# A change to a kernel

A Trainium2 kernel in raw Bass. Each change is traced through the code before it is run; then its result is given, and at the end why.

## The inputs

From the reference program:

~~~python
D_MODEL = 1024
BATCH = 1
SEQ = 1024
DEPTH = 2
CHUNK = 64
Q_BLOCK = 128
RMS_EPS = 1e-6
N_BUCKETS = 32
MAX_DISTANCE = 128
A_HEADS = 4
A_HEAD_DIM = 64
A_V_DIM = 2 * A_HEAD_DIM
A_WIDTH = A_HEADS * A_V_DIM
B_HEADS = 8
B_HEAD_DIM = 64
B_WIDTH = B_HEADS * B_HEAD_DIM
IDX_HEADS = 8
IDX_DIM = 64
TOPK_MAX = 256
BIAS_HEADS = A_HEADS + B_HEADS
L0_WIDTH = A_WIDTH + B_WIDTH
L0_SIZES = (A_HEADS * 2 * A_HEAD_DIM, A_HEADS * 2 * A_HEAD_DIM, A_WIDTH,
            B_WIDTH, B_HEAD_DIM, B_HEAD_DIM,
            IDX_HEADS * IDX_DIM, IDX_DIM, IDX_HEADS,
            L0_WIDTH)
L0_COLS = sum(L0_SIZES)
C_HEADS = 16
C_NOPE = 64
C_ROPE = 32
C_V = 64
Q_LORA = 384
KV_LORA = 256
C_WIDTH = C_HEADS * C_V
ROPE_THETA = 10000.0
L1_SIZES = (Q_LORA, KV_LORA, C_ROPE, C_WIDTH)
L1_COLS = sum(L1_SIZES)
N_EVEN = (DEPTH + 1) // 2
N_ODD = DEPTH // 2
DEPTH_2 = 1
HEAD_DIM = 64
MIX_WIDTH = D_MODEL
ATTN_WIDTH = MIX_WIDTH // 2
FOURIER_WIDTH = MIX_WIDTH - ATTN_WIDTH
Q_PER_KV = 4
def setup_inputs(seed=0):
    out = dict(first_inputs(seed))
    for name, value in second_inputs(seed + 1).items():
        if name != "x":
            out[name + "_2"] = value
    return out
def setup_inputs(seed=0):
    import zlib
    import numpy as np
    out = dict(_drawn_inputs(seed))
    spreads = {}
    factors = {'e_norm': 3.543,
     'e_lam_k1': 5.14,
     'e_lam_q2': 5.408,
     'e_subln': 7.591,
     'o_norm': 8.0,
     'o_q_norm': 8.0,
     'o_kv_norm': 8.0,
     'final_norm': 2.769,
     'rel_bias_2': 4.604,
     'b_ada_2': 3.554,
     'norm_mix_g_2': 8.0,
     'norm_ffn_g_2': 8.0,
     'b_fourier_2': 8.0,
     'q_norm_g_2': 8.0,
     'k_norm_g_2': 8.0,
     'sink_2': 8.0}
    for name, (base, spread) in spreads.items():
        noise = np.random.default_rng([zlib.crc32(name.encode()), seed]).standard_normal(out[name].shape)
        drawn = base * np.exp(spread * noise) if base else spread * noise
        out[name] = __import__('jax').numpy.asarray(drawn.astype(out[name].dtype))
    for name, factor in factors.items():
        out[name] = (out[name] * factor).astype(out[name].dtype)
    return out
~~~

## The kernel

This version passes the check below. Parts that the changes do not touch are left out, as marked.

~~~python
import math
from contextlib import ExitStack
import numpy as np
import concourse.bass as bass
from concourse import mybir
F32 = mybir.dt.float32
F32R = mybir.dt.float32r
I32 = mybir.dt.int32
U32 = mybir.dt.uint32
ALU = mybir.AluOpType
ACT = mybir.ActivationFunctionType
AX = mybir.AxisListType
P = 128
SEQ = 1024
D = 1024
NB = SEQ // P
KD = D // P
EPS = 1e-6
# ... lines 19 to 22 left out
A_HEADS, A_DIM, A_V = 4, 64, 128
B_HEADS, B_DIM = 8, 64
LAM_INIT = 0.8 - 0.6 * math.exp(-0.3 * 0)
C_HEADS, C_NOPE, C_ROPE, C_V = 16, 64, 32, 64
C_DIM = C_NOPE + C_ROPE
Q_LORA, KV_LORA = 384, 256
W_HEADS, W_KV, W_DIM = 8, 2, 64
EXPERTS, CAP, FF = 16, 128, 1024
REL_LEN, REL_ZERO = 512, 255
class Core:
    def __init__(self, nc, ctx):
        self.nc, self.ctx = nc, ctx
        self.scope = ctx
        self.taken = []
    def sb(self, name, shape, dtype=F32):
        return self.scope.enter_context(self.nc.sbuf_tensor(name, shape, dtype))
    def sem(self, name):
        self.taken.append(self.nc.alloc_semaphore(name=name))
        return self.taken[-1]
    def clear_semaphores(self):
        self.nc.clear_and_free_semaphores(self.taken)
        self.nc.all_engine_barrier()
        self.taken = []
# ... lines 46 to 51 left out
        self.sem, self.n, self.eng = core.sem(name), 0, None
# ... lines 53 to 58 left out
def rows(ap):
    return ap.rearrange("(k p) n -> p k n", p=P)
# ... lines 61 to 70 left out
        self.dot, self.ex, self.ready = k.sem("tb_dot"), k.sem("tb_exp"), k.sem("tb_rows")
        self.link = Chain(k, "tb_chain")
# ... lines 73 to 83 left out
        nc, ps = self.nc, self.t.ps
# ... lines 85 to 88 left out
        nc, link, ps, rows_ = self.nc, self.link, self.t.ps, self.t.bias_rows
        link.eng = e
# ... lines 91 to 95 left out
        nc, link = self.nc, self.link
# ... lines 97 to 106 left out
        nc, link, neg = self.nc, self.link, self.t.neglam
# ... lines 108 to 112 left out
    def __init__(self, k, tag, t, src, gain, hT, ndim=D, keep=None, mod=None, copy_d=None, pre_gain=None, banks=range(4), xbuf=None,
                 split=None, junk=None, whole=None):
        self.nc, self.t, self.src, self.gain, self.hT, self.ndim = k.nc, t, src, gain, hT, ndim
        self.mod, self.copy_d, self.pre_gain, self.keep, self.banks = mod, copy_d, pre_gain, keep, banks
        self.kc = ndim // P
        per = min(4, self.kc)
# ... lines 119 to 127 left out
        self.junk = k.sb(f"{tag}_junk", [P, ndim])[:] if junk is None else junk
        self.gcol = k.sb(f"{tag}_g", [P, self.kc])
        self.eps = k.sb(f"{tag}_eps", [P, 1])
        self.stat = k.sb(f"{tag}_stat", [P, 3, 2 * NB])
        self.g_in, self.eps_set = k.sem(f"{tag}_gin"), k.sem(f"{tag}_eps")
        self.squares = k.sem(f"{tag}_sq")
        self.root = k.sem(f"{tag}_root")
        self.scaled = k.sem(f"{tag}_scaled")
        self.turned, self.moved = k.sem(f"{tag}_turned"), k.sem(f"{tag}_moved")
        self.out = k.sems(f"{tag}_out", self.BUFS) if copy_d is not None else None
        self.link = Chain(k, f"{tag}_chain")
        self.n_roots = 0
        self.split, self.done, self.per = split, self.moved, self.NG
# ... lines 141 to 161 left out
        last = b - self.BUFS
# ... lines 163 to 170 left out
    def store(self, e):
        for b in range(NB):
            e.wait_ge(self.scaled if self.pre_gain is None else self.pre_done, b + 1)
            e.dma_start(self.copy_d[b * P:(b + 1) * P, :], self.X(b)).then_inc(self.out[b % self.BUFS], 16)
        for i in range(self.BUFS):
            e.wait_ge(self.out[i], 16 * len(range(i, NB, self.BUFS)))
# ... lines 177 to 183 left out
        self.nc.scalar.activation(self.junk, self.X(b), ACT.Square, accum_out=self.stat[:, 0, col]).then_inc(self.squares, 1)
# ... lines 185 to 196 left out
        for _ in self.dve_steps(e):
            pass
    def dve_steps(self, e):
        nc, link, t, stat = self.nc, self.link, self.t, self.stat
        link.eng = e
# ... lines 202 to 259 left out
        k.scope = scope
        norm = Norm(k, *args)
        block = scope.enter_context(k.nc.Block())
        @block.sync
        def _(e):
            norm.load_gains(e)
            if norm.keep is None:
                for b in range(NB):
                    norm.load(e, b)
        @block.gpsimd
        def _(e):
            if norm.copy_d is not None:
                norm.store(e)
        @block.scalar
        def _(e):
            for b in range(NB):
                norm.act(e, b)
        @block.vector
        def _(e):
            norm.dve(e)
        @block.tensor
        def _(e):
            for b in range(NB):
                norm.pe(e, b)
# ... lines 284 to 293 left out
    def __init__(self, k, tag, t, hT, kc, strips, wbuf, banks, norm=None, sequence=None):
        self.k, self.t, self.hT, self.kc, self.strips, self.w, self.banks = k, t, hT, kc, strips, wbuf, banks
        self.norm = norm
        self.w_in = k.sems(f"{tag}_win", len(wbuf))
        self.made = k.sem(f"{tag}_made")
        self.put = k.sem(f"{tag}_put")
        self.sequence = sequence or [(i, j) for i, s in enumerate(strips) for j in range(s.groups)]
        self.turn = {item: g for g, item in enumerate(self.sequence)}
# ... lines 302 to 315 left out
    def sp(self, e, after=()):
# ... lines 317 to 342 left out
        nc, hT = self.k.nc, self.hT
        s, w, g = self.strips[i], self.w[self.slot[i]], self.turn[i, j]
        bank = self.banks[g % len(self.banks)]
# ... lines 346 to 385 left out
        high = [k.sb(f"{tag}_wh{i}", [P, KD, n], F32R) for i, n in enumerate(wide)]
        Projection.__init__(self, k, tag, t, None, KD, strips, high, banks, norm)
        self.raw, self.high_at = raw, high_at
# ... lines 389 to 391 left out
        n, (_, ap) = self.strips[i].n, self.strips[i].loads[0]
# ... lines 393 to 427 left out
        bank = self.banks[g % len(self.banks)]
# ... lines 429 to 445 left out
def put_T(nc, dst, c0=0):
# ... lines 447 to 450 left out
def put_K(nc, dst, c0=0, c1=None):
# ... lines 452 to 469 left out
        self.ready = k.sem(f"{tag}_gready")
        self.stored = k.sems(f"{tag}_gst", 2)
# ... lines 472 to 493 left out
    def __init__(self, block, maps, values, chunk=None, joined=False, out=None, after=None):
        self.block, self.maps, self.values, self.chunk, self.joined = block, maps, values, chunk, joined
        self.out, self.after = out, after
# ... lines 497 to 502 left out
        self.n, self.bank, self.engine, self.moved, self.slot, self.used = n, 4 + n % 2, engine, moved, slot, used
class PairAttention:
    def __init__(self, k, tag, t, pairs, scale, tiled, lhs_out, w_out, w_in, gate_in, add_end, q_ready=None, mover=None,
                 gate=None, aside=None, heads=0, gain=None, gained=None, tiles={}):
        self.k, self.t, self.pairs, self.scale, self.tiled = k, t, pairs, scale, tiled
        self.lhs_out, self.w_out, self.w_in, self.gate_in, self.add_end = lhs_out, w_out, w_in, gate_in, add_end
        self.q_ready, self.gate, self.aside, self.heads, self.gain, self.gained = q_ready, gate, aside, heads, gain, gained
        self.per = len(pairs) // NB
        self.order = [pairs[i * self.per].block for i in range(NB)]
        mover = mover or (lambda side: "act")
        sb, sem = k.sb, k.sem
# ... lines 514 to 517 left out
        self.stat = sb(f"{tag}_stat", [P, 6, 8])
# ... lines 519 to 521 left out
        self.ready, self.turned, self.inverse = sem(f"{tag}_ready"), sem(f"{tag}_turned"), sem(f"{tag}_inverse")
# ... lines 523 to 526 left out
        self.made, self.y_half, self.y_done = sem(f"{tag}_out_made"), sem(f"{tag}_y_half"), sem(f"{tag}_y_done")
        self.y_stored = k.sems(f"{tag}_y_stored", 2)
# ... lines 529 to 531 left out
        self.link = Chain(k, f"{tag}_dve_chain")
# ... lines 533 to 565 left out
        n, at = divmod(u, self.per)
# ... lines 567 to 573 left out
        for u, side in heads:
# ... lines 575 to 581 left out
        for c, side, u in sorted(todo):
# ... lines 583 to 590 left out
        for side in pair.sides:
# ... lines 592 to 685 left out
    def move(self, e, engine, u, g):
        pair = self.pairs[u]
        n = pair.groups[g][1] * P
        for side in pair.sides:
# ... lines 690 to 695 left out
            dst, src = self.pT[x.slot][:, 0:n], self.t.ps[:, x.bank, 0:n]
# ... lines 697 to 700 left out
    def act_exp(self, e, u, side):
# ... lines 702 to 704 left out
        if u >= 2:
            e.wait_ge(self.turned, self.turned_by[u - 2])
        if m.sink is not None:
            nc.scalar.activation(self.stat[:, 4, s], m.sink, ACT.Exp, bias=self.stat[:, 1, s])
        nc.scalar.activation(self.p[2 * (u % 2) + side][:, 0:pair.width], self.S(u, side)[:, 0:pair.width], ACT.Exp,
                             bias=self.stat[:, 1, s], scale=self.scale,
                             accum_out=self.stat[:, 2, s]).then_inc(self.exped, 1)
    def act_y(self, e, pieces):
        nc, t = self.k.nc, self.t
        for n, h, c in pieces:
# ... lines 715 to 723 stand in the diff
                self.act_exp(e, nxt, 0)
            if cur:
# ... lines 726 to 733 left out
    def dve_top(self, e, u, side):
        nc, link, st, pair = self.k.nc, self.link, self.stat, self.pairs[u]
# ... lines 736 to 739 left out
        def add_max(c, tile):
            part = S[:, c:c + tile.shape[1]]
# ... lines 742 to 765 left out
        nc, link, st, pair = self.k.nc, self.link, self.stat, self.pairs[u]
# ... lines 767 to 781 left out
        both = slice(2 * u % 8, 2 * u % 8 + 2)
# ... lines 783 to 804 left out
        dst, r = self.mixT[n % 2][:, pair.chunk, :], self.scale_out[:]
# ... lines 806 to 811 left out
        self.link.eng = e
# ... lines 813 to 826 left out
    def load_gate(self, e, n, half, gateT_d):
        if n:
            if half == 0 and self.heads:
                e.wait_ge(self.moved["dve"], self.turns[self.per * (n - 1) + self.heads + 2, "mix"].moved)
            else:
                e.wait_ge(self.mixed, self.per * (n - 1) + self.per // 2 * (half + 1))
        c = slice(half * KD // 2, (half + 1) * KD // 2)
# ... lines 834 to 845 stand in the diff
def offset_bias(tensor_ap, heads, first, n):
    return bass.AP(tensor_ap.tensor, heads[0] * P * REL_LEN + REL_ZERO - first,
# ... lines 848 to 855 left out
def layer0(k, a, t):
    with ExitStack() as persist:
        k.scope = persist
# ... lines 859 to 866 left out
        bias = k.sb("l0_bias", [P, A_HEADS + B_HEADS, 2 * P])
# ... lines 868 to 874 left out
    k.scope = scope
# ... lines 876 to 901 left out
    logits, cut, used = k.sem("l0_logits"), k.sem("l0_relu"), k.sem("l0_relu_used")
    b_in, rel_out = k.sem("l0_bias_in"), k.sems("l0_rel_out", 2)
    link = Chain(k, "l0_dve")
# ... lines 905 to 908 left out
    first = [(KI, 1), (QI, 4), (QI, 5), (QI, 6), (QI, 7), (WI, 1)]
# ... lines 910 to 913 left out
    made = chosen = 0
# ... lines 915 to 927 left out
        block = s.enter_context(nc.Block())
# ... lines 929 to 948 left out
        def _(e):
            e.wait_ge(tables.ready, 2)
            e.wait_ge(pr.made, pr.turn[KA, 0] + 1)
            e.dma_start(t.rel1_d, t.bias_rows[0:12, :].unsqueeze(1).broadcast_to([12, P, REL_LEN])).then_inc(rel_out[0], 16)
            e.dma_start(t.rel2_d, t.bias_rows[32:40, :].unsqueeze(1).broadcast_to([8, P, REL_LEN])).then_inc(rel_out[1], 16)
            gate.pool(e)
            e.wait_ge(b_in, 16)
            nc.gpsimd.memset(bias[0:CHUNK, :, P + CHUNK:2 * P], NEG)
            e.wait_ge(rel_out[1], 16)
# ... lines 958 to 1050 left out
        k.scope = scope
        wo = k.sb("l0_wo", [P, KD, D])
        xb = [k.sb(f"l0_xb{i}", [P, D]) for i in range(2)]
# ... lines 1054 to 1057 left out
        w_in, gain_in = k.sem("l0_wo_in"), k.sem("l0_subln_in")
# ... lines 1059 to 1079 left out
            def link(ins):
                nonlocal ops
                ops += 1
                ins.then_inc(done, 1)
                e.wait_ge(done, ops)
# ... lines 1085 to 1109 left out
        def add_end(e, n, y):
            e.wait_ge(x_in[n % 2], 16 * (n // 2 + 1))
            return nc.gpsimd.tensor_tensor(y[:], y[:], xb[n % 2][:], ALU.add)
# ... lines 1113 to 1133 left out
        def _(e):
            at.pe(e)
        @block.scalar
        def _(e):
            at.act(e)
        @block.vector
        def _(e):
            at.dve(e)
        @block.gpsimd
        def _(e):
            e.wait_ge(gain_in, 16)
            nc.gpsimd.tensor_scalar(subln[:], subln[:], 1.0 - LAM_INIT, None, ALU.mult).then_inc(gained, 1)
            for n in range(NB):
                norm_a(e, n)
                if n:
                    at.pool(e, n - 1)
            at.pool(e, NB - 1)
# ... lines 1151 to 1191 left out
        def _(e):
            nq.load_gains(e)
            nkv.load_gains(e)
            pr.sp(e, (1, 5))
            for c in range(KV_LORA // P):
                e.wait_ge(pr.lows, 2 * G1 + c + 1)
                for i in range(2):
                    e.dma_start(wkv[c][:, i, :].rearrange("p (h n) -> p h n", n=C_NOPE),
                                a["o_w_ukv"][0][c * P:(c + 1) * P, :].rearrange("p (h i n) -> p i h n", i=2, n=C_NOPE)[:, i]).then_inc(wkv_in, 16)
        @block.vector
        def _(e):
            for b in norm.dve_steps(e):
                if b == 1:
                    pr.dve_low(e, 0)
                if b == 5:
                    pr.dve_low(e, 1)
            pr.dve_low(e, G0)
            for b in nq.dve_steps(e):
                if b == 1:
                    pr.dve_low(e, G1)
            nkv.dve(e)
        @block.gpsimd
        def _(e):
            gate.pool(e)
        @block.tensor
        def _(e):
            for item in pr.order():
                if len(item) == 1:
                    norm.pe(e, item[0])
                else:
                    pr.pe_group(e, *item)
                    if item[0] == G0 and item[1]:
                        nq.pe(e, item[1] - 1)
                    elif item == (G1, 0):
                        nq.pe(e, NB - 1)
                    elif item[0] == G1:
                        nkv.pe(e, item[1] - 1)
            nkv.pe(e, NB - 1)
# ... lines 1230 to 1266 left out
        def _(e):
            e.dma_start(cos[:], a["c_cos"].rearrange("(b p) n -> p b n", p=P)).then_inc(rope_in, 16)
            e.dma_start(sin[:], a["c_sin"].rearrange("(b p) n -> p b n", p=P)).then_inc(rope_in, 16)
            e.dma_start(wq[:], rows(a["o_w_uq"][0])).then_inc(wq_in, 16)
            for b in range(NB):
                e.wait_ge(qmoved, 4 * (b + 1))
                e.dma_start(t.qT_d[b], qT[b % 2][:].rearrange("p h n -> p (h n)")).then_inc(stored[b % 2], 16)
            for i in range(2):
                e.wait_ge(stored[i], 16 * (NB // 2))
# ... lines 1276 to 1438 left out
def layer1_attend(k, a, t, kT, v, room, room1, room2, room3, room4):
    nc = k.nc
    with ExitStack() as scope:
# ... lines 1442 to 1467 left out
        def add_end(e, n, y):
            if n == 0:
                e.wait_ge(w_in, 16)
            e.wait_ge(x_in[n % 2], 16 * (n // 2 + 1))
            return nc.gpsimd.tensor_tensor(y[:], y[:], xb[n % 2][:], ALU.add)
# ... lines 1473 to 1503 left out
        def _(e):
            at.pe(e)
        @block.scalar
        def _(e):
            ada.act(e)
            at.act(e)
        @block.vector
        def _(e):
            at.dve(e)
            ada.dve(e)
        @block.gpsimd
        def _(e):
            ada.start(e)
            first = [ada.steps * sum(b + 5 for b in order[:n]) // sum(b + 5 for b in order) for n in range(NB + 1)]
            for n in range(NB):
                for i in range(first[n], first[n + 1]):
                    ada.step(e, i)
                if n:
                    at.pool(e, n - 1)
            at.pool(e, NB - 1)
class ModulationRows:
    NM = 6 * KD
    def __init__(self, k, t):
        self.nc, self.t = k.nc, t
        self.m_row = k.sb("mod_rows", [self.NM, P])
        self.turned, self.moved, self.out = (k.sem(f"mod_{n}") for n in ("turned", "moved", "out"))
    def pe(self):
        self.nc.tensor.transpose(self.t.ps[0:self.NM, 7, 0:P], self.t.mod[:], self.t.ident[:]).then_inc(self.turned, 1)
    def act(self, e):
        e.wait_ge(self.turned, 1)
        self.nc.scalar.activation(self.m_row[:], self.t.ps[0:self.NM, 7, 0:P], ACT.Copy).then_inc(self.moved, 1)
    def store(self, e):
        e.wait_ge(self.moved, 1)
# ... lines 1537 to 1548 stand in the diff
            hT = [k.sb(f"m_hT{part}", [P, KD, SEQ], F32R) for part in "hl"]
            raw = [k.sb(f"m_raw{i}", [P, KD // 2, 512]) for i in range(2)]
            norm = Norm(k, "nm", t, t.x2_d, a["norm_mix_g_2_col"], None, D, None,
                        (t.mod[:, KD:2 * KD], t.mod[:, 0:KD]), t.x3_d, a["final_norm"], split=hT, junk=ufT[:, 0, :],
                        whole=[ufT[:, i, :].rearrange("p (c n) -> p c n", n=P) for i in (1, 2)])
# ... lines 1554 to 1567 left out
            def _(e):
                pr.sp(e, (1, 5))
            @block.vector
            def _(e):
                for b in norm.dve_steps(e):
                    if b == 2:
                        pr.dve_low(e, 0)
                    if b == 6:
                        pr.dve_low(e, 1)
                pr.dve_low(e, 2)
            @block.gpsimd
            def _(e):
                total.store(e)
                norm.store(e)
                total.stored(e)
            @block.tensor
            def _(e):
                total.pe()
                e.wait_ge(total.moved, 1)
                pr.pe(e)
            @block.scalar
            def _(e):
                total.act(e)
                pr.act(e)
        k.scope = persist
        yfT = k.sb("m_yfT", [P, 4, SEQ])
# ... lines 1594 to 1600 stand in the diff
    QUARTER = SEQ // 4
    order = [2 * j + b for b in range(2) for j in range(4)]
    with ExitStack() as scope:
# ... lines 1604 to 1614 left out
        seq_in, small = k.sems("f_seq_in", 2), k.sem("f_small_in")
# ... lines 1616 to 1619 left out
        summed, mean, root, normed, turned, moved = (k.sem(f"f_{n}") for n in ("summed", "mean", "root", "normed", "turned", "moved"))
# ... lines 1621 to 1623 left out
        def _(e):
            e.dma_start(chan[:], a["c_chan"]).then_inc(small, 16)
            e.dma_start(wf[:].rearrange("c (g d) -> c g d", d=64), a["w_fourier_2"][0].rearrange("g c d -> c g d")).then_inc(small, 16)
            e.dma_start(bcol[:], a["b_fourier_2_col"]).then_inc(small, 16)
            for i in range(2):
                for g, n in ((gq, "q_norm_g_2"), (gk, "k_norm_g_2")):
                    e.dma_start(g[64 * i:64 * i + 64, :], a[n][0].unsqueeze(1), allow_slow_non_contiguous=True).then_inc(small, 16)
            for i, n in enumerate(("c_seq_cos", "c_seq_sin")):
                e.dma_start(seq[i][:].rearrange("p b r m -> p b (r m)"), rows(a[n])).then_inc(seq_in[i], 16)
        @block.gpsimd
        def _(e):
            nc.gpsimd.memset(bd[:].rearrange("p a b c -> p (a b c)"), 0.0).then_inc(zero, 1)
            e.wait_ge(zero, 1)
# ... lines 1637 to 1698 left out
        def _(e):
# ... lines 1700 to 1720 left out
            for b in range(NB):
                for x, n, at in ((qtok, W_HEADS, 0), (ktok, W_KV, W_HEADS)):
                    link(nc.vector.tensor_tensor(sq[:, 0:n * W_DIM], x[:, b, :], x[:, b, :], ALU.mult))
                    link(nc.vector.reduce_sum(ms[:, 0, b, at:at + n], sq[:, 0:n * W_DIM].rearrange("p (h d) -> p h d", d=W_DIM), AX.X))
            nc.vector.tensor_scalar(ms[:, 1, :, :], ms[:, 0, :, :], 1.0 / W_DIM, EPS, ALU.mult, ALU.add).then_inc(mean, 1)
            e.wait_ge(root, 1)
            link(nc.vector.reciprocal(ms[:, 3, :, :], ms[:, 2, :, :]))
            for b in range(NB):
                for x, n, at in ((qtok, W_HEADS, 0), (ktok, W_KV, W_HEADS)):
# ... lines 1730 to 1736 stand in the diff
        bias = k.sb("w_bias", [P, W_HEADS, 3 * P])
        wo = k.sb("w_wo", [P, KD, D])
        xb = [k.sb(f"w_xb{i}", [P, D]) for i in range(2)]
        g1 = k.sb("w_g1", [P, D])
        sink = k.sb("w_sink", [P, W_HEADS])
        w_in, b_in = k.sem("w_wo_in"), k.sem("w_bias_in")
        x_in = k.sems("w_x_in", 2)
        scaled = k.sem("w_scaled")
        pairs = []
        for b in range(NB):
# ... lines 1747 to 1749 left out
            for c in range(W_HEADS // 2):
# ... lines 1751 to 1756 left out
                pairs.append(Pair(b, maps, lambda j, side, k0=k0, kv=kv: v[:, k0 + j, kv * W_DIM:(kv + 1) * W_DIM], c))
        def add_end(e, b, y):
            nc.gpsimd.tensor_tensor(y[:], y[:], g1[:], ALU.mult).then_inc(scaled, 1)
            e.wait_ge(scaled, b + 1)
            e.wait_ge(x_in[b % 2], 16 * (b // 2 + 1))
# ... lines 1762 to 1768 stand in the diff
            e.dma_start(bias[:, :, :], offset_bias(t.rel2_d, range(8), P, 3 * P)).then_inc(b_in, 16)
            e.dma_start(sink[:], a["sink_2"].broadcast_to([P, W_HEADS])).then_inc(b_in, 16)
            e.dma_start(wo[:], rows(a["w_out_2"][0])).then_inc(w_in, 16)
            e.dma_start(g1[:], t.mod_d[2 * D:3 * D].unsqueeze(0).broadcast_to([P, D])).then_inc(w_in, 16)
            for b in range(NB):
                if b >= 2:
                    e.wait_ge(at.y_done, b - 1)
                e.dma_start(xb[b % 2][:], t.x3_d[b * P:(b + 1) * P, :]).then_inc(x_in[b % 2], 16)
# ... lines 1777 to 1783 stand in the diff
        @block.scalar
        def _(e):
            e.wait_ge(b_in, 32)
            at.act(e)
        @block.vector
# ... lines 1789 to 1813 stand in the diff
    GATE, UP, DOWN = range(3)
    def __init__(self, k, a):
# ... lines 1816 to 1830 stand in the diff
        if m == self.GATE:
            return 6 * x - 2 if x else 0
        return 6 * x + 6 if x + 1 < EXPERTS else 6 * x + 4
# ... lines 1834 to 1840 stand in the diff
                if self.at(x, m) == n // 2 * 2:
                    self.load(e, n, m, x)
    def high(self, e, n):
        if n < self.N:
            i = n % self.SLOTS
            e.wait_ge(self.w_in[n % self.RAWS], 16 * (n // self.RAWS + 1))
# ... lines 1847 to 1940 stand in the diff
    w_used, w_split = weights.used, weights.split
    done = lambda x, m: weights.at(x, m) + 2
# ... lines 1943 to 1958 stand in the diff
        block = scope.enter_context(nc.Block())
# ... lines 1960 to 1966 stand in the diff
                    e.wait_ge(w_split, n - RAWS + 1)
                weights.load_at(e, n)
            with e.Fori(1, EXPERTS // 2 - 1) as pair:
                for n in range(12):
                    m = (DOWN, UP, GATE)[n // 2 % 3]
                    e.wait_ge(w_split, pair * 12 + (n - RAWS + 1))
                    weights.load(e, n, m, pair * 2 + (n // 6 + {DOWN: -1, UP: 0, GATE: 1}[m]))
            for n in range(weights.N - 12, weights.N):
                e.wait_ge(w_split, n - RAWS + 1)
# ... lines 1976 to 2054 left out
        def _(e):
            def rows_x(x):
                if x < EXPERTS:
                    if x:
                        e.wait_ge(xready, x)
                    for c in range(KD):
                        e.wait_ge(xturn, 2 * x + c // 4 + 1)
                        last = nc.scalar.activation(xf[:, c, :], ps[:, 4 + c // 4, (c % 4) * P:(c % 4 + 1) * P], ACT.Identity,
                                                    scale=gain[:, c:c + 1], bias=t.mod[:, 3 * KD + c:3 * KD + c + 1])
                    last.then_inc(xmoved, 1)
                    e.wait_ge(xmoved, x + 1)
                    if x >= 2:
                        e.wait_ge(w_used, done(x - 2, UP))
                    nc.scalar.activation(flat(xT[x % 2][0][:]), flat(xf[:]), ACT.Copy).then_inc(xhigh, 1)
            def first_of_h(x):
                if x < EXPERTS:
                    e.wait_ge(w_used, done(x, GATE))
# ... lines 2072 to 2078 stand in the diff
            first_of_h(0)
            for x in range(EXPERTS):
                weights.high(e, 6 * x + 5)
# ... lines 2082 to 2084 left out
                for i in range(2):
# ... lines 2086 to 2088 left out
                    nc.scalar.activation(flat(hT[0][:, 4 * i:4 * i + 4, :]), ps[:, 2 + i, :], ACT.Copy).then_inc(hhigh, 1)
# ... lines 2090 to 2094 left out
                weights.high(e, 6 * x + 10)
        @block.vector
        def _(e):
            def low_x(x):
                if x < EXPERTS:
# ... lines 2100 to 2107 stand in the diff
                weights.low(e, n)
            for x in range(EXPERTS):
                weights.low(e, 6 * x + 5)
# ... lines 2111 to 2114 left out
                nc.vector.tensor_tensor(h[:], h[:], ps[:, 2:4, :].rearrange("p a n -> p (a n)"), ALU.mult).then_inc(hready, 1)
                weights.low(e, 6 * x + 6)
                for i in range(2):
                    e.wait_ge(hhigh, 2 * x + i + 1)
                    part = slice(4 * i, 4 * i + 4)
# ... lines 2120 to 2149 left out
def constants():
# ... lines 2151 to 2161 left out
    turn = 2 * np.pi * (np.arange(64)[:, None] * np.arange(64)[None, :] % 64) / 64
# ... lines 2163 to 2166 left out
    turn = 2 * np.pi * (np.arange(SEQ // 4)[:, None] * freq[None, :] % SEQ) / SEQ
# ... lines 2168 to 2170 left out
def build_program(nc, a, out):
    with ExitStack() as ctx:
        k = Core(nc, ctx)
        t = shared(k)
        t.out = out
        layer0(k, a, t)
# ... lines 2177 to 2185 stand in the diff
        "b_fourier_2", "q_norm_g_2", "k_norm_g_2", "sink_2", "w_out_2", "w_router_2", "w_gate_2", "w_up_2", "w_down_2"]
def laid_out(inputs):
    arrays = {n: np.ascontiguousarray(inputs[n]) for n in _INS}
# ... lines 2189 to 2202 left out
~~~

## The check

Each version is built for the chip and then run in the instruction-level simulator with its race detector on. The run must end, and the outputs must be finite and agree with the reference within bounds. A version can fail by a data race, a semaphore race, a deadlock, NaN or inf, wrong values, a read of memory that it has not written, or a refusal by the build. The simulator fills memory that was never written with NaN and refuses most reads of bytes that still belong to an earlier tile.

## Change 1, to the kernel above

~~~diff
--- before.py
+++ after.py
@@ -715,9 +715,9 @@
             if c < KD - 1:
                 continue
             e.wait_ge(self.made, 2 * n + h + 1)
-            if n >= 2 and h == 0:
+            if n >= len(self.y) and h == 0:
                 e.wait_ge(self.y_stored[n % 2], 16 * (n // 2))
-            nc.scalar.activation(self.y[n % 2][:, h * 512:(h + 1) * 512], t.ps[:, 7, :], ACT.Copy).then_inc(self.y_half, 1)
+            nc.scalar.activation(self.y[n % len(self.y)][:, h * 512:(h + 1) * 512], t.ps[:, 7, :], ACT.Copy).then_inc(self.y_half, 1)
     def act(self, e):
         for _, nxt, cur in self.steps():
             if nxt is not None:
@@ -834,12 +834,12 @@
         e.dma_start(self.gate[:, c, :], gateT_d[self.order[n], :, c, :]).then_inc(self.gate_in[half], 16)
     def pool(self, e, n):
         e.wait_ge(self.y_half, 2 * (n + 1))
-        self.add_end(e, n, self.y[n % 2]).then_inc(self.y_done, 1)
+        self.add_end(e, n, self.y[n % len(self.y)]).then_inc(self.y_done, 1)
         e.wait_ge(self.y_done, n + 1)
     def store(self, e, n, dst):
         b = self.order[n]
         e.wait_ge(self.y_done, n + 1)
-        e.dma_start(dst[b * P:(b + 1) * P, :], self.y[n % 2][:]).then_inc(self.y_stored[n % 2], 16)
+        e.dma_start(dst[b * P:(b + 1) * P, :], self.y[n % len(self.y)][:]).then_inc(self.y_stored[n % 2], 16)
     def stored(self, e):
         for i in range(2):
             e.wait_ge(self.y_stored[i], 16 * (NB // 2))
@@ -1537,12 +1537,10 @@
         e.dma_start(self.t.mod_d.rearrange("(j p) -> j p", p=P), self.m_row[:]).then_inc(self.out, 16)
     def stored(self, e):
         e.wait_ge(self.out, 16)
-def mixing(k, a, t):
+def mixing(k, a, t, ufT, qtok):
     with ExitStack() as persist:
         k.scope = persist
         v = k.sb("m_v", [P, NB, W_KV * W_DIM])
-        ufT = k.sb("m_ufT", [P, 4, SEQ])
-        qtok = k.sb("m_q", [P, NB, W_HEADS * W_DIM])
         ktok = k.sb("m_k", [P, NB, W_KV * W_DIM])
         with ExitStack() as inner:
             k.scope = inner
@@ -1594,7 +1592,8 @@
         qT = k.sb("m_qT", [P, 4, SEQ])
         kk = k.sb("m_kk", [P, W_KV, SEQ])
         fourier_stage(k, a, t, ufT, yfT, qtok, ktok, qT, kk)
-        window_attend(k, a, t, yfT, qT, kk, v)
+        keep = [x[:].rearrange("p c n -> p (c n)")[:, i * D:(i + 1) * D] for x in (ufT, qtok) for i in range(4)]
+        return keep, window_attend(k, a, t, yfT, qT, kk, v, keep)
 def fourier_stage(k, a, t, ufT, yfT, qtok, ktok, qT, kk):
     nc, ps = k.nc, t.ps
     PAIRS = 4
@@ -1730,7 +1729,7 @@
                     view = x[:, b, :].rearrange("p (h d) -> p h d", d=W_DIM)
                     link(nc.vector.tensor_tensor(view, view, ms[:, 3, b, at:at + n].unsqueeze(2).broadcast_to([P, n, W_DIM]), ALU.mult))
             nc.vector.nop().then_inc(normed, 1)
-def window_attend(k, a, t, yfT, qT, kk, v):
+def window_attend(k, a, t, yfT, qT, kk, v, keep):
     nc = k.nc
     with ExitStack() as scope:
         k.scope = scope
@@ -1762,7 +1761,8 @@
             return nc.gpsimd.tensor_tensor(y[:], y[:], xb[b % 2][:], ALU.add)
         at = PairAttention(k, "a2", t, pairs, W_DIM ** -0.5, True,
                            lambda n, b, c: yfT[:, c, b * P:(b + 1) * P] if c < 4 else at.mixT[n % 2][:, c - 4, :], wo,
-                           (w_in, 32), None, add_end, mover=lambda side: "dve" if side else "act")
+                           (w_in, 32), None, add_end, mover=lambda side: "dve" if side else "act", tiles={"y": keep})
+        added = k.sem("w_added")
         block = scope.enter_context(nc.Block())
         @block.sync
         def _(e):
@@ -1777,7 +1777,6 @@
                 if b:
                     at.store(e, b - 1, t.out)
             at.store(e, NB - 1, t.out)
-            at.stored(e)
         @block.tensor
         def _(e):
             at.pe(e)
@@ -1789,25 +1788,32 @@
         def _(e):
             e.wait_ge(b_in, 32)
             at.dve(e)
+            b = NB - 1
+            e.wait_ge(w_in, 32)
+            e.wait_ge(x_in[b % 2], 16 * (b // 2 + 1))
+            for i in range(2):
+                c = slice(i * 512, i * 512 + 512)
+                e.wait_ge(at.y_half, 2 * b + i + 1)
+                nc.vector.tensor_tensor(keep[b][:, c], keep[b][:, c], g1[:, c], ALU.mult).then_inc(added, 1)
+                e.wait_ge(added, i + 1)
+                last = nc.vector.tensor_tensor(keep[b][:, c], keep[b][:, c], xb[b % 2][:, c], ALU.add)
+            last.then_inc(at.y_done, 1)
         @block.gpsimd
         def _(e):
             e.wait_ge(w_in, 32)
-            for b in range(NB):
+            for b in range(NB - 1):
                 at.pool(e, b)
-def experts(k, a, t):
-    nc = k.nc
+        return at
+def experts(k, a, t, ufT, qtok, keep, at):
     with ExitStack() as persist:
         k.scope = persist
         weights = ExpertWeights(k, a)
         gate_w = k.sb("e_gate", [P, EXPERTS])
         token = k.sb("e_token", [P, EXPERTS], U32)
-        with ExitStack() as scope:
-            k.scope = scope
-            hT = k.sb("e_hT", [P, KD, SEQ])
-            norm_stage(k, "ne", t, t.out, a["norm_ffn_g_2_col"], hT, D, None,
-                       (t.mod[:, 4 * KD:5 * KD], t.mod[:, 3 * KD:4 * KD]), t.xn_d)
-            router_stage(k, a, t, hT, gate_w, token, weights)
-        expert_stage(k, a, t, gate_w, token, weights)
+        gain = k.sb("e_gain", [P, KD])
+        router_stage(k, a, t, keep, at, gate_w, token, gain, weights)
+        weights.raw.append(ufT[:].rearrange("p c n -> p (c n)").rearrange("p (k n) -> p k n", n=FF))
+        expert_stage(k, a, t, gate_w, token, gain, weights, qtok[:].rearrange("p c n -> p (c n)"))
 class ExpertWeights:
     SLOTS, RAWS = 3, 4
     HK = KD // 2
@@ -1816,15 +1822,13 @@
         self.nc = k.nc
         self.mats = [a["w_gate_2"][0], a["w_up_2"][0], a["w_down_2"][0]]
         self.N = 6 * EXPERTS
-        self.raw = [k.sb(f"x_raw{i}", [P, self.HK, FF]) for i in range(self.SLOTS)]
+        self.raw = [k.sb(f"x_raw{i}", [P, self.HK, FF])[:] for i in range(self.SLOTS)]
         self.k = k
         self.w = [[k.sb(f"x_w{i}{part}", [P, self.HK, FF], F32R) for part in "hl"] for i in range(self.SLOTS)]
         self.w_in = k.sems("x_w_in", self.RAWS)
         self.high_made = k.sem("x_w_high")
         self.split = k.sem("x_w_split")
         self.used = k.sem("x_w_used")
-    def last_raw(self):
-        self.raw.append(self.k.sb("x_raw3", [P, self.HK, FF]))
     def at(self, x, m):
         if m == self.UP:
             return 6 * x + 2
@@ -1834,7 +1838,7 @@
     def load(self, e, n, m, x):
         half = slice((n % 2) * self.HK * P, (n % 2 + 1) * self.HK * P)
         src = self.mats[m][x, half, :] if isinstance(x, int) else self.mats[m][bass.ds(x, 1), half, :].rearrange("a b c -> (a b) c")
-        e.dma_start(self.raw[n % self.RAWS][:], rows(src)).then_inc(self.w_in[n % self.RAWS], 16)
+        e.dma_start(self.raw[n % self.RAWS], rows(src)).then_inc(self.w_in[n % self.RAWS], 16)
     def load_at(self, e, n):
         for x in range(EXPERTS):
             for m in range(3):
@@ -1847,94 +1851,194 @@
             if n >= self.SLOTS:
                 e.wait_ge(self.used, n - self.SLOTS + 1)
             self.nc.scalar.activation(self.w[i][0][:].rearrange("p k n -> p (k n)"),
-                                      self.raw[n % self.RAWS][:].rearrange("p k n -> p (k n)"), ACT.Copy).then_inc(self.high_made, 1)
+                                      self.raw[n % self.RAWS].rearrange("p k n -> p (k n)"), ACT.Copy).then_inc(self.high_made, 1)
     def low(self, e, n):
         if n < self.N:
             i = n % self.SLOTS
             e.wait_ge(self.high_made, n + 1)
             high, rest = (x[:].rearrange("p k n -> p (k n)") for x in self.w[i])
-            self.nc.vector.tensor_tensor(rest, self.raw[n % self.RAWS][:].rearrange("p k n -> p (k n)"), high.bitcast(F32),
+            self.nc.vector.tensor_tensor(rest, self.raw[n % self.RAWS].rearrange("p k n -> p (k n)"), high.bitcast(F32),
                                          ALU.subtract).then_inc(self.split, 1)
-def router_stage(k, a, t, hT, gate_w, token, weights):
+def router_stage(k, a, t, keep, at, gate_w, token, gain, weights):
     nc, ps = k.nc, t.ps
-    E = EXPERTS
+    E, HALF = EXPERTS, NB // 2
     with ExitStack() as scope:
         k.scope = scope
         wr = k.sb("r_w", [P, KD, 32])
-        part = k.sb("r_part", [P, 2 * P])
-        aff = k.sb("r_aff", [P, NB, P])
+        wg = k.sb("r_wg", [P, KD, 32])
+        eps = k.sb("r_eps", [P, 1])
+        stat = k.sb("r_stat", [P, 3, NB])
+        junk = k.sb("r_junk", [P, D])
+        hT = [k.sb(f"r_hT{i}", [P, KD, P]) for i in range(2)]
+        const = k.sb("r_const", [P, 1])
+        sums = k.sb("r_sums", [P, E])
+        part = k.sb("r_part", [P, 2, P])
+        aff = k.sb("r_aff", [P, HALF, 64])
         s = k.sb("r_s", [P, 3, NB])
-        affT = k.sb("r_affT", [E, SEQ])
-        val = k.sb("r_val", [E, CAP])
-        idx = k.sb("r_idx", [E, CAP], U32)
-        idxf = k.sb("r_idxf", [E, CAP])
-        w_in, padded, made, kept, laid, sub, ex, soft, turned, chosen = (
-            k.sem(f"r_{n}") for n in ("w_in", "padded", "made", "kept", "laid", "sub", "exp", "soft", "turned", "chosen"))
+        affT = k.sb("r_affT", [48, SEQ // 2])
+        val = k.sb("r_val", [48, CAP])
+        idx = k.sb("r_idx", [48, CAP], U32)
+        flip = k.sb("r_flip", [48, 2, CAP])
+        later = k.sb("r_later", [P, 2, E])
+        g_in, w_in, x_out = k.sem("r_g_in"), k.sem("r_w_in"), k.sem("r_x_out")
+        ready, squares, root, scaled = k.sem("r_ready"), k.sem("r_squares"), k.sem("r_root"), k.sem("r_scaled")
+        xturn, xmoved = k.sem("r_xturn"), [k.sem("r_dve_moved"), k.sem("r_act_moved")]
+        shifted, made, kept, laid = k.sem("r_shifted"), k.sem("r_made"), k.sem("r_kept"), k.sem("r_laid")
+        sub, ex, soft, turned, chosen, listed = (k.sem(f"r_{n}") for n in ("sub", "exp", "soft", "turned", "chosen", "listed"))
         link = Chain(k, "r_chain")
         block = scope.enter_context(nc.Block())
+        a_ = aff[:].rearrange("p j (i n) -> p (j i) n", n=32)[:, :, 0:E]
         per = lambda i: s[:, i, :].unsqueeze(2).broadcast_to([P, NB, E])
-        TOK = SEQ // 4
+        bank = lambda b, i: 4 + 2 * (b % 2) + i
+        logits = ps[:, 3, 0:NB * E].rearrange("p (b n) -> p b n", n=E)
         @block.sync
         def _(e):
             e.dma_start(wr[:, :, 0:E], rows(a["w_router_2"][0])).then_inc(w_in, 16)
+            e.dma_start(gain[:], a["norm_ffn_g_2_col"]).then_inc(g_in, 16)
             for n in range(weights.SLOTS):
                 weights.load_at(e, n)
+            at.stored(e)
+        @block.gpsimd
+        def _(e):
+            for b in range(NB):
+                e.wait_ge(scaled, b + 1)
+                e.dma_start(t.xn_d[b * P:(b + 1) * P, :], keep[b]).then_inc(x_out, 16)
+            e.wait_ge(x_out, 16 * NB)
         @block.tensor
         def _(e):
+            def turn(b):
+                e.wait_ge(scaled, b + 1)
+                for i in range(2):
+                    if b >= 2:
+                        e.wait_ge(xmoved[i], b - 1)
+                    for c in range(4):
+                        last = nc.tensor.transpose(ps[:, bank(b, i), c * P:(c + 1) * P], keep[b][:, (4 * i + c) * P:(4 * i + c + 1) * P], t.ident[:])
+                    last.then_inc(xturn, 1)
+            def route(b):
+                e.wait_ge(xmoved[0], b + 1)
+                e.wait_ge(xmoved[1], b + 1)
+                if b >= 2:
+                    e.wait_ge(kept, b - 1)
+                for i in range(2):
+                    for g in range(4):
+                        c = 4 * i + g
+                        last = nc.tensor.matmul(ps[32 * g:32 * g + 32, b % 2, 0:P], wg[:, c, :], hT[b % 2][:, c, :],
+                                                start=i == 0, stop=i == 1)
+                last.then_inc(made, 1)
+            def lay(b):
+                e.wait_ge(kept, b + 1)
+                at_ = 2 * (b % HALF) + b // HALF
+                nc.tensor.matmul(logits[:, at_, :], part[:, b % 2, :], sums[:], start=True, stop=True).then_inc(laid, 1)
+            turn(0)
             e.wait_ge(w_in, 16)
-            e.wait_ge(padded, 1)
+            e.wait_ge(ready, 1)
             for c in range(KD):
-                for j in range(4):
-                    last = nc.tensor.matmul(ps[32 * j:32 * j + 32, 0, 0:TOK], wr[:, c, :], hT[:, c, j * TOK:(j + 1) * TOK],
-                                            start=c == 0, stop=c == KD - 1)
-            last.then_inc(made, 1)
-            e.wait_ge(kept, 1)
+                last = nc.tensor.matmul(ps[0:32, 2, 0:1], wr[:, c, :], t.mod[:, 3 * KD + c:3 * KD + c + 1],
+                                        start=c == 0, stop=c == KD - 1)
+            last.then_inc(shifted, 1)
+            turn(1)
+            e.wait_ge(ready, 2)
+            for b in range(NB):
+                route(b)
+                if b + 2 < NB:
+                    turn(b + 2)
+                if b:
+                    lay(b - 1)
+            lay(NB - 1)
+            e.wait_ge(soft, 1)
+            for j in range(HALF):
+                last = nc.tensor.transpose(ps[0:64, 0, j * P:(j + 1) * P], aff[:, j, :], t.ident[:])
+            last.then_inc(turned, 1)
+            e.wait_ge(chosen, 1)
+            nc.tensor.transpose(ps[:, 3, 0:E], val[0:E, :], t.ident[0:E, 0:E])
+            nc.tensor.transpose(ps[:, 3, E:2 * E], flip[0:E, 1, :], t.ident[0:E, 0:E])
             for i in range(2):
-                last = nc.tensor.transpose(ps[:, 3, i * P:(i + 1) * P], part[:, i * P:(i + 1) * P], t.ident[:])
-            last.then_inc(laid, 1)
-            e.wait_ge(soft, 1)
+                last = nc.tensor.transpose(ps[:, 3, (2 + i) * E:(3 + i) * E], flip[32:32 + E, i, :], t.ident[32:32 + E, 32:32 + E])
+            last.then_inc(listed, 1)
+        @block.scalar
+        def _(e):
+            def square(b):
+                nc.scalar.activation(junk[:], keep[b], ACT.Square, accum_out=stat[:, 0, b:b + 1]).then_inc(squares, 1)
+                e.wait_ge(squares, b + 1)
+                nc.scalar.activation(stat[:, 1, b:b + 1], stat[:, 0, b:b + 1], ACT.Sqrt, bias=eps[:], scale=1.0 / D).then_inc(root, 1)
+            e.wait_ge(ready, 1)
+            square(0)
+            square(1)
             for b in range(NB):
-                last = nc.tensor.transpose(ps[:, 1 + b // 4, (b % 4) * P:(b % 4 + 1) * P], aff[:, b, :], t.ident[:])
-            last.then_inc(turned, 1)
-            e.wait_ge(chosen, 2)
-            nc.tensor.transpose(ps[:, 3, 0:E], val[:], t.ident[0:E, 0:E])
-            nc.tensor.transpose(ps[:, 3, E:2 * E], idxf[:], t.ident[0:E, 0:E]).then_inc(turned, 1)
-        @block.scalar
-        def _(e):
+                if b + 2 < NB:
+                    square(b + 2)
+                e.wait_ge(xturn, 2 * b + 2)
+                if b >= 2:
+                    e.wait_ge(made, b - 1)
+                nc.scalar.activation(hT[b % 2][:, 4:8, :].rearrange("p c n -> p (c n)"), ps[:, bank(b, 1), :], ACT.Copy).then_inc(xmoved[1], 1)
+            nc.scalar.activation(junk[:, 0:1], eps[:], ACT.Exp)
             e.wait_ge(sub, 1)
-            nc.scalar.activation(aff[:, :, 0:E], aff[:, :, 0:E], ACT.Exp).then_inc(ex, 1)
+            nc.scalar.activation(a_, a_, ACT.Exp).then_inc(ex, 1)
             for n in range(weights.SLOTS):
                 weights.high(e, n)
         @block.vector
         def _(e):
             link.eng = e
-            nc.vector.memset(wr[:, :, E:32], 0.0).then_inc(padded, 1)
+            def scale(b):
+                e.wait_ge(root, b + 1)
+                link(nc.vector.reciprocal(stat[:, 2, b:b + 1], stat[:, 1, b:b + 1]))
+                nc.vector.tensor_scalar(keep[b], keep[b], stat[:, 2, b:b + 1], None, ALU.mult).then_inc(scaled, 1)
+            def keep_part(b):
+                e.wait_ge(made, b + 1)
+                if b >= 2:
+                    e.wait_ge(laid, b - 1)
+                nc.vector.tensor_scalar(part[:, b % 2, :], ps[:, b % 2, 0:P], const[:], None, ALU.add).then_inc(kept, 1)
+            nc.vector.memset(eps[:], EPS)
+            nc.vector.memset(wr[:, :, E:32], 0.0).then_inc(ready, 1)
+            link(nc.vector.memset(const[:], 0.0))
+            scale(0)
             link(nc.vector.memset(aff[:], 0.0))
-            e.wait_ge(made, 1)
-            nc.vector.tensor_copy(part[:], ps[:, 0, 0:TOK]).then_inc(kept, 1)
-            e.wait_ge(laid, 1)
-            a_ = aff[:, :, 0:E]
-            for i in range(2):
-                logits = ps[:, 3, i * P:(i + 1) * P].rearrange("p (j n) -> p j n", n=32)[:, :, 0:E]
-                link(nc.vector.tensor_copy(aff[:, i::2, 0:E], logits))
-            link(nc.vector.reduce_max(s[:, 0, :], a_, AX.X))
-            nc.vector.tensor_tensor(a_, a_, per(0), ALU.subtract).then_inc(sub, 1)
+            link(nc.vector.memset(wg[:], 0.0))
+            link(nc.vector.tensor_tensor(sums[:], t.ident[:, 0:E], t.ident[:, 32:32 + E], ALU.add))
+            for i in (64, 96):
+                link(nc.vector.tensor_tensor(sums[:], sums[:], t.ident[:, i:i + E], ALU.add))
+            scale(1)
+            e.wait_ge(g_in, 16)
+            link(nc.vector.scalar_tensor_tensor(gain[:], t.mod[:, 4 * KD:5 * KD], 1.0, gain[:], ALU.add, ALU.mult))
+            e.wait_ge(w_in, 16)
+            nc.vector.tensor_tensor(wg[:, :, 0:E], wr[:, :, 0:E], gain[:].unsqueeze(2).broadcast_to([P, KD, E]), ALU.mult).then_inc(ready, 1)
+            e.wait_ge(shifted, 1)
+            link(nc.vector.tensor_copy(const[0:E, :], ps[0:E, 2, 0:1]))
+            for b in range(NB):
+                if b + 2 < NB:
+                    scale(b + 2)
+                e.wait_ge(xturn, 2 * b + 1)
+                if b >= 2:
+                    e.wait_ge(made, b - 1)
+                nc.vector.tensor_copy(hT[b % 2][:, 0:4, :].rearrange("p c n -> p (c n)"), ps[:, bank(b, 0), :]).then_inc(xmoved[0], 1)
+                if b:
+                    keep_part(b - 1)
+            keep_part(NB - 1)
+            e.wait_ge(laid, NB)
+            link(nc.vector.reduce_max(s[:, 0, :], logits, AX.X))
+            nc.vector.tensor_tensor(a_, logits, per(0), ALU.subtract).then_inc(sub, 1)
             e.wait_ge(ex, 1)
             link(nc.vector.reduce_sum(s[:, 1, :], a_, AX.X))
             link(nc.vector.reciprocal(s[:, 2, :], s[:, 1, :]))
             nc.vector.tensor_tensor(a_, a_, per(2), ALU.mult).then_inc(soft, 1)
             e.wait_ge(turned, 1)
-            link(nc.vector.tensor_copy(affT[:], ps[0:E, 1:3, :].rearrange("p a n -> p (a n)")))
+            link(nc.vector.tensor_copy(affT[:], ps[0:48, 0, :]))
             for i in range(CAP // 8):
                 c = slice(8 * i, 8 * i + 8)
                 link(nc.vector.max(val[:, c], affT[:]))
                 link(nc.vector.max_index(idx[:, c], val[:, c], affT[:]))
                 link(nc.vector.match_replace(affT[:], val[:, c], affT[:], TAKEN))
-            nc.vector.tensor_copy(idxf[:], idx[:]).then_inc(chosen, 2)
-            e.wait_ge(turned, 2)
-            link(nc.vector.tensor_copy(gate_w[:], ps[:, 3, 0:E]))
-            link(nc.vector.tensor_copy(token[:], ps[:, 3, E:2 * E]))
-def expert_stage(k, a, t, gate_w, token, weights):
+            nc.vector.tensor_copy(flip[0:E, 1, :], idx[0:E, :])
+            nc.vector.tensor_copy(flip[32:48, 0, :], val[32:48, ::-1])
+            nc.vector.tensor_copy(flip[32:48, 1, :], idx[32:48, ::-1]).then_inc(chosen, 1)
+            e.wait_ge(listed, 1)
+            first, first_at, second, second_at = (ps[:, 3, i * E:(i + 1) * E] for i in range(4))
+            nc.vector.tensor_tensor(gate_w[:], first, second, ALU.max)
+            nc.vector.tensor_tensor(later[:, 0, :], second, first, ALU.is_gt)
+            link(nc.vector.scalar_tensor_tensor(later[:, 1, :], second_at, float(SEQ // 2), first_at, ALU.add, ALU.subtract))
+            link(nc.vector.tensor_tensor(later[:, 1, :], later[:, 1, :], later[:, 0, :], ALU.mult))
+            link(nc.vector.tensor_tensor(token[:], later[:, 1, :], first_at, ALU.add))
+def expert_stage(k, a, t, gate_w, token, gain, weights, room):
     nc, ps = k.nc, t.ps
     HK, SLOTS, RAWS, w = weights.HK, weights.SLOTS, weights.RAWS, weights.w
     GATE, UP, DOWN = weights.GATE, weights.UP, weights.DOWN
@@ -1943,16 +2047,12 @@
     LAST = EXPERTS - 1
     with ExitStack() as scope:
         k.scope = scope
-        weights.last_raw()
-        xg = k.sb("x_g", [P, D])
-        xf = k.sb("x_f", [P, KD, P])
+        xg, h, yo = (room[:, i * D:(i + 1) * D] for i in range(3))
+        xf = room[:, 3 * D:4 * D].rearrange("p (c n) -> p c n", n=P)
         xT = [[k.sb(f"x_T{i}{part}", [P, KD, P], F32R) for part in "hl"] for i in range(2)]
-        h = k.sb("x_h", [P, FF])
         hT = [k.sb(f"x_hT{part}", [P, KD, P], F32R) for part in "hl"]
-        yo = k.sb("x_y", [P, D])
         g2 = k.sb("x_g2", [P, D])
-        gain = k.sb("x_gain", [P, KD])
-        small, gained, gathered, scattered = k.sem("x_small"), k.sem("x_gained"), k.sem("x_gathered"), k.sem("x_scattered")
+        small, gathered, scattered = k.sem("x_small"), k.sem("x_gathered"), k.sem("x_scattered")
         xturn, xmoved, xhigh, xready = k.sem("x_turned"), k.sem("x_moved"), k.sem("x_high"), k.sem("x_ready")
         silu, hready = k.sem("x_silud"), k.sem("x_hready")
         hturn, hhigh, hsplit, yready = k.sem("x_hturned"), k.sem("x_hhigh"), k.sem("x_hsplit"), k.sem("x_yready")
@@ -1960,7 +2060,6 @@
         flat = lambda ap: ap.rearrange("p k n -> p (k n)")
         @block.sync
         def _(e):
-            e.dma_start(gain[:], a["norm_ffn_g_2_col"]).then_inc(small, 16)
             e.dma_start(g2[:], t.mod_d[5 * D:6 * D].unsqueeze(0).broadcast_to([P, D])).then_inc(small, 16)
             for n in range(SLOTS, 12):
                 if n >= RAWS:
@@ -2072,7 +2171,6 @@
                     if x:
                         e.wait_ge(hturn, 2 * x)
                     nc.scalar.activation(h[:], ps[:, 0:2, :].rearrange("p a n -> p (a n)"), ACT.Silu).then_inc(silu, 1)
-            e.wait_ge(gained, 1)
             rows_x(0)
             weights.high(e, 3)
             weights.high(e, 4)
@@ -2100,8 +2198,7 @@
                     e.wait_ge(xhigh, x + 1)
                     nc.vector.tensor_tensor(flat(xT[x % 2][1][:]), flat(xf[:]), flat(xT[x % 2][0][:]).bitcast(F32),
                                             ALU.subtract).then_inc(xready, 1)
-            e.wait_ge(small, 32)
-            nc.vector.scalar_tensor_tensor(gain[:], t.mod[:, 4 * KD:5 * KD], 1.0, gain[:], ALU.add, ALU.mult).then_inc(gained, 1)
+            e.wait_ge(small, 16)
             weights.low(e, 0)
             low_x(0)
             for n in range(1, 5):
@@ -2177,9 +2274,11 @@
         k.clear_semaphores()
         layer1(k, a, t)
         k.clear_semaphores()
-        mixing(k, a, t)
-        k.clear_semaphores()
-        experts(k, a, t)
+        k.scope = ctx
+        ufT = k.sb("m_ufT", [P, 4, SEQ])
+        qtok = k.sb("m_q", [P, NB, W_HEADS * W_DIM])
+        keep, at = mixing(k, a, t, ufT, qtok)
+        experts(k, a, t, ufT, qtok, keep, at)
 _INS = ["x", "rel_bias", "e_norm", "e_w_in", "e_lam_q1", "e_lam_k1", "e_lam_q2", "e_lam_k2", "e_subln", "e_w_o",
         "o_norm", "o_w_in", "o_q_norm", "o_w_uq", "o_kv_norm", "o_w_ukv", "o_w_o", "final_norm", "c_2",
         "rel_bias_2", "w_ada_2", "b_ada_2", "norm_mix_g_2", "norm_ffn_g_2", "w_in_2", "w_fourier_2",
~~~

### Trace

1. The diff in order.
 - `act_y`, `pool`, `store`: `self.y` is indexed by `n % len(self.y)`; `y_stored[n % 2]` keeps its two semaphores.
 - `mixing`: `ufT`, `qtok` become arguments; `keep` is eight [128, 1024] views of them.
 - `window_attend`: `tiles={"y": keep}`, new `added`, no `at.stored(e)`, block 7 finished on Vector, Pool runs blocks 0 to 6.
 - `experts`: no `norm_stage`; `raw[3]` is `ufT`, `room` is `qtok`.
 - `router_stage`: norm in place in `keep`, PSUM banks 0 to 7, new semaphores, `at.stored(e)` on sync.
 - `expert_stage`: `gain` arrives finished, `small` counts 16.
 - `build_program`: `ufT`, `qtok` in `ctx`; the last `clear_semaphores` is gone.

2. Views. `ufT` has 4*1024 = 4096 fp32 columns, `qtok` 8*512 = 4096; each gives four 1024-column slices, 4 KiB apiece. All eight are distinct. `window_attend` takes `yfT, qT, kk, v` and not the old contents, so overwriting the old data is allowed. How `tiles` is read is left out; eight entries in `self.y` follow from its use.

3. Does `act_y` overwrite a live tile? With eight tiles, `n >= len(self.y)` is false for n = 0 to 7. Each n has its own tile, so no reuse inside this stage. A consequence is that ScalarE no longer waits for any store.

4. Who increments `y_done`? Pool: `self.add_end(...).then_inc(self.y_done, 1)` for n = 0 to 6, then `e.wait_ge(self.y_done, n + 1)`. Vector: `last.then_inc(at.y_done, 1)` for block 7. Sync: `store(n)` waits for n + 1.
 First trip: n = 0, Pool waits `y_half` 2, multiplies, waits `scaled` 1, adds, `y_done` = 1; the store of tile 0 goes. Middle trip: n = 3, `y_half` 8, `y_done` = 4. Until then Pool is the only source.

5. Last trips. Pool n = 6 waits `y_half` >= 14, `scaled` >= 7, `x_in[0]` >= 64. Vector block 7 waits `w_in` 32, `x_in[1]` >= 64, then `y_half` >= 15 and 16. Is Vector's increment held behind Pool's seventh? `x_in[1]` reaches 64 by the load for b = 7, issued after `e.wait_ge(at.y_done, b - 1)`, that is 6: Pool's block 5, not 6. `y_half` 15 and 16 come from ScalarE, which per step 3 waits for no store, and whose printed wait is `made`. `added` is Vector's own. The printed lines offer no path from Pool's block 6 add to Vector's increment.

6. Effect: with `y_done` at 6, Vector may raise it to 7 while Pool is still on tile 6. Then `store(6)`, waiting for 7, is met by block 7's increment and reads `keep[6]` unfinished; Pool's own wait for 7 is met by it as well. The engines are independent processors, and the Trainium skill's architecture page says they synchronise only through semaphores. Before the change all eight increments came from Pool. This is a wait that two different increments can meet. `store(7)` at 8 needs both and is sound.

7. Vector's halves: each multiply is waited on through `added` 1 and 2 before its add. The first add has no increment; the last add on the same in-order queue carries it.

8. Router against the stores. `scale(b)` waits `root`, then writes `keep[b]` in place. The window stage's DMA reads of `keep[b]` signal `y_stored`, and the only wait is `at.stored(e)` on sync, at the end of its router queue. Does Vector take that order from anywhere? `root` comes from ScalarE squares, behind `ready` and `squares`; none waits on `y_stored`. The end of a block is not shown to wait for DMA completion. So the output store's read and the in-place scale may be unordered, which would be a second fault, later than step 6.

9. Removed semaphore clear: `at.y_stored` must survive into the router, and it does, since `taken` is not cleared. `w_in` of the attention and `r_w_in` are distinct objects.

10. Router matmuls. `route(b)` uses bank b % 2, four quadrants, i = 0 with start and i = 1 without; each quadrant opens its own group. Reuse at b = 2 waits `kept` >= 1. Transposes use banks 4 to 7; `turn(2)` waits `xmoved` >= 1 on both sides. `hT[0]` rewritten at b = 2 waits `made` >= 1. These close.

11. Layout. `at_ = 2 * (b % 4) + b // 4`: b = 0 gives 0, b = 5 gives 3, b = 7 gives 7, matching `(j i)` of `a_`. `aff` is zeroed, so rows 16 to 31 of `affT` are defined. `sums` folds four 32-row groups; `const` adds the shift once, in rows 0 to 15.

12. Final merge. `nc.vector.tensor_tensor(gate_w[:], first, second, ALU.max)` takes two tensor inputs from PSUM bank 3, as do the `is_gt` and the `scalar_tensor_tensor`. The Trainium skill's PSUM page says VectorE may take only one, and that the chip reads the second as zeros without an error. That threatens the gates and token numbers, but whether the build or simulator acts on it is not settled by the printed lines.

13. Expert reuse. `raw[3]` on `ufT` and `room` on `qtok` are written after the router block, where Pool waits `x_out` 128 for all eight stores. `gain` is written on Vector long before the experts. `small` now counts one DMA, 16. These close.

14. Weighing. The earliest fault is the `y_done` count: from block 6 on, two engines increment it with nothing ordering them, and `store(6)` waits for a value either can supply. The in-place scale against output stores, if it is unordered, comes later, and the two-PSUM operands later still. The forecast is a semaphore race on `y_done`, with a data race on `keep` as the nearest alternative.

Verdict before the run: it fails with a semaphore race (chance of passing: 12 in 100).

### Result

The version was refused by the build.

~~~text
AssertionError: tensor_tensor: in0 and in1 cannot both be in PSUM; an instruction reads at most one non-scalar input from PSUM (copy one to SBUF first)
  line 2281, in build_program: experts(k, a, t, ufT, qtok, keep, at)
  line 1814, in experts: router_stage(k, a, t, keep, at, gate_w, token, gain, weights)
  line 1979, in router_stage: @block.vector
  line 2036, in _: nc.vector.tensor_tensor(gate_w[:], first, second, ALU.max)
~~~

## Trying a fix

Step 12 found this: at line 2036 `first` and `second` are in0 and in1, both in PSUM bank 3; `is_gt` and `second_at`/`first_at` repeat it. One SBUF copy in the free `part` serves all. The order missing in step 6 is supplied too, with a wait for the one doubted in step 8.

~~~diff
--- before.py
+++ after.py
@@ -1790,4 +1790,5 @@
             at.dve(e)
             b = NB - 1
+            e.wait_ge(at.y_done, NB - 1)
             e.wait_ge(w_in, 32)
             e.wait_ge(x_in[b % 2], 16 * (b // 2 + 1))
@@ -1992,4 +1993,5 @@
             nc.vector.memset(wr[:, :, E:32], 0.0).then_inc(ready, 1)
             link(nc.vector.memset(const[:], 0.0))
+            at.stored(e)
             scale(0)
             link(nc.vector.memset(aff[:], 0.0))
@@ -2033,5 +2035,6 @@
             nc.vector.tensor_copy(flip[32:48, 1, :], idx[32:48, ::-1]).then_inc(chosen, 1)
             e.wait_ge(listed, 1)
-            first, first_at, second, second_at = (ps[:, 3, i * E:(i + 1) * E] for i in range(4))
+            link(nc.vector.tensor_copy(part[:, 0, 0:4 * E], ps[:, 3, 0:4 * E]))
+            first, first_at, second, second_at = (part[:, 0, i * E:(i + 1) * E] for i in range(4))
             nc.vector.tensor_tensor(gate_w[:], first, second, ALU.max)
             nc.vector.tensor_tensor(later[:, 0, :], second, first, ALU.is_gt)
~~~

The merge now reads only SBUF, from 64 columns of `part` that `laid` at 8 has freed, so no space is added. Vector's `y_done` increment follows Pool's seventh, and `scale(0)` follows all output reads, 64 on each `y_stored`. Neither wait needs work behind it, so no deadlock is expected. What remains is the unbuilt expert stage: the semaphore total without the clear, its SBUF total, and orders resting on left-out lines. Chance of passing: 62 in 100.

The patched version failed with a data race.

~~~text
PsumBankConflict: PSUM bank conflict (core 0): PE WRITE(ps) and the earlier PE WRITE(ps) both use PSUM bank 3, partitions 0-31, and nothing orders them: the earlier instruction is PE instruction #6123 and engine PE is only synchronized with PE instructions through #6121. PSUM collision: two Tensor Engine matmuls from different row tiles (stationary operands at SBUF partitions 0 and 32, tiling mode 32x128) write the same PSUM bank quadrant (partitions 0-127 and 0-127) without ordering. The PE array runs different row tiles of one tiling mode concurrently; on trn2 this is NRT error 1004 (PSUM_COLLISION) at 4 or more fp32 columns per matmul and silently wrong sums at 1-2 columns. Order the two with a semaphore wait, or put them on different banks. (neuron-cc's scheduler fences such pairs, in a pass concourse does not run; Tile serializes the accesses to each PSUM bank.)
[cut]
~~~

### A second try, on top of the first

The first fault is gone: the merge now builds, and another fault that the refusal hid shows. After `chosen`, TensorE issues four transposes into bank 3 with no wait between them. The first two read `val[0:E]` and `flip[0:E]`, row tile 0; the next two read `flip[32:32 + E]`, row tile 32. All write partitions 0-127. The message's earlier write, #6123, is likely the second transpose, while PE is synchronized only through #6121. Queue order does not keep different row tiles of one tiling mode apart, even on disjoint columns. The change added these transposes. A repair has to complete the second before the third: it raises `listed` to 1, PE waits for that, and Vector waits for 2. The other printed router matmuls use all 128 rows, so none repeats it.

~~~diff
--- before.py
+++ after.py
@@ -1953,5 +1953,6 @@
             e.wait_ge(chosen, 1)
             nc.tensor.transpose(ps[:, 3, 0:E], val[0:E, :], t.ident[0:E, 0:E])
-            nc.tensor.transpose(ps[:, 3, E:2 * E], flip[0:E, 1, :], t.ident[0:E, 0:E])
+            nc.tensor.transpose(ps[:, 3, E:2 * E], flip[0:E, 1, :], t.ident[0:E, 0:E]).then_inc(listed, 1)
+            e.wait_ge(listed, 1)
             for i in range(2):
                 last = nc.tensor.transpose(ps[:, 3, (2 + i) * E:(3 + i) * E], flip[32:32 + E, i, :], t.ident[32:32 + E, 32:32 + E])
@@ -2034,5 +2035,5 @@
             nc.vector.tensor_copy(flip[32:48, 0, :], val[32:48, ::-1])
             nc.vector.tensor_copy(flip[32:48, 1, :], idx[32:48, ::-1]).then_inc(chosen, 1)
-            e.wait_ge(listed, 1)
+            e.wait_ge(listed, 2)
             link(nc.vector.tensor_copy(part[:, 0, 0:4 * E], ps[:, 3, 0:4 * E]))
             first, first_at, second, second_at = (part[:, 0, i * E:(i + 1) * E] for i in range(4))
~~~

TensorE passes 1 on its own increment, so it cannot deadlock, and the second increment comes after that wait. Vector at 2 reads all four results. The last two transposes share one row tile, so queue order serves them. The run has got through the build and up to this group, so the semaphore and space totals hold. What remains is the merge's values and the expert stage's reuse of `ufT` and `qtok`. Chance of passing: 80 in 100.

The patched version passed the check.

The pass confirms that the wait between the two row tiles cures the collision; the patched version was not run on a chip. The second try's "The change added these transposes" is too broad: the `val` one stood before, and the pair from partition 32 is new. Its "A repair has to complete the second before the third" is too strict: the message also allows different banks. No run tested the `y_done` wait alone; `at.stored(e)` keeps the first scale behind all output stores. The `y_done` wait could stand lower, before the last add.

## Why change 1 failed

Two rules decide the case. A Vector instruction takes at most one tensor input from PSUM; the Trainium skill's PSUM page states this. Before the change `gate_w` and `token` were each a copy of one PSUM slice, so nothing could break it.

The same page gives the second rule: TensorE writes from different row tiles may not reach one bank and quadrant at the same time, whatever the columns. Before, both closing transposes read from partition 0.

The trace in hindsight. Step 12 quoted the exact instruction and its two illegal companions, and cited the rule, but left its enforcement unsettled. Step 14 then ranked it last by its place in the program. That order is wrong for an operand error: the operands are fixed by the printed slices on every schedule, and a refusal at build precedes any simulated race.

The trace missed the second fault. Step 10 checks the transposes in banks 4 to 7 and stops before the closing ones in bank 3, which mix operands at partitions 0 and 32.

The semaphore fault of steps 5 and 6 follows from the printed lines, though parts of the attention that could order the two increments are left out. No run shows it: the version of change 1 was never simulated, and both runs that were already held the `y_done` wait.

No run shown here reports step 8's suspicion, the in-place `scale` against the output stores. What happens to outstanding stores at the end of a block is not printed.

To carry over. When a change adds a Vector instruction that combines two tensors, trace each input to its memory; two PSUM slices as `in0` and `in1` are refused. Rank such a fault ahead of any race, however late in the kernel the instruction runs. For TensorE writes into one bank and quadrant, compare the start partitions of the operands too: different row tiles of one tiling mode need a wait, an explicit drain or separate banks.
